# A change to a kernel

A Trainium2 kernel in raw Bass. Each change is traced through the code before it is run; then its result is given, and at the end why.

## The inputs

From the reference program:

~~~python
D_MODEL = 2048
BATCH = 1
SEQ = 256
DEPTH = 2
HEAD_DIM = 128
A_WIDTH = D_MODEL // 2
A_GROUPS = A_WIDTH // 128
CHUNK = 128
B_HEADS = (D_MODEL // 2) // HEAD_DIM
B_WIDTH = B_HEADS * HEAD_DIM
DILATED_PAIRS = ((128, 1), (512, 4), (2048, 16))
ATT_BLOCK = 128
C_HEADS = D_MODEL // HEAD_DIM
C_WIDTH = C_HEADS * HEAD_DIM
D_FF = 4 * D_MODEL
N_EVEN = (DEPTH + 1) // 2
N_ODD = DEPTH // 2
RMS_EPS = 1e-6
LN_EPS = 1e-5
kernel_name = "hybrid_gmlp_dilated_stickbreak_trunk"
_drawn_inputs = setup_inputs
def setup_inputs(seed: int = 0) -> dict:
    key = jax.random.key(seed)
    ks = jax.random.split(key, 16)
    f32 = jnp.float32
    def nrm(k, shape, scale):
        return jax.random.normal(k, shape, f32) * scale
    def gain(k, shape):
        return 1.0 + 0.02 * jax.random.normal(k, shape, f32)
    return {
        "x": jax.random.normal(ks[0], (BATCH, SEQ, D_MODEL), f32),
        "norm_pre_mix": gain(ks[1], (DEPTH, D_MODEL)),
        "norm_post_mix": gain(ks[2], (DEPTH, D_MODEL)),
        "norm_pre_ffn": gain(ks[3], (DEPTH, D_MODEL)),
        "norm_post_ffn": gain(ks[4], (DEPTH, D_MODEL)),
        "ab_w_in": nrm(ks[5], (N_EVEN, D_MODEL, 2 * A_WIDTH + 3 * B_WIDTH), D_MODEL ** -0.5),
        "sgu_ln_g": gain(ks[6], (N_EVEN, A_WIDTH)),
        "sgu_ln_b": nrm(ks[7], (N_EVEN, A_WIDTH), 0.02),
        "sgu_w": nrm(ks[8], (N_EVEN, A_GROUPS, CHUNK, CHUNK), CHUNK ** -0.5),
        "sgu_b": 1.0 + nrm(ks[9], (N_EVEN, A_GROUPS, CHUNK), 0.1),
        "ab_w_out": nrm(ks[10], (N_EVEN, A_WIDTH + B_WIDTH, D_MODEL), (A_WIDTH + B_WIDTH) ** -0.5),
        "sb_w_in": nrm(ks[11], (N_ODD, D_MODEL, 3 * C_WIDTH), D_MODEL ** -0.5),
        "sb_w_out": nrm(ks[12], (N_ODD, C_WIDTH, D_MODEL), C_WIDTH ** -0.5),
        "ffn_w1": nrm(ks[13], (DEPTH, D_MODEL, D_FF), D_MODEL ** -0.5),
        "ffn_w2": nrm(ks[14], (DEPTH, D_FF, D_MODEL), D_FF ** -0.5),
    }
def setup_inputs(seed=0):
    import zlib
    import numpy as np
    out = dict(_drawn_inputs(seed))
    spreads = {}
    factors = {'norm_post_mix': 2.941,
     'norm_pre_ffn': 3.245,
     'norm_post_ffn': 10.363,
     'sgu_ln_g': 6.931,
     'sgu_ln_b': 7.124}
    for name, (base, spread) in spreads.items():
        noise = np.random.default_rng([zlib.crc32(name.encode()), seed]).standard_normal(out[name].shape)
        drawn = base * np.exp(spread * noise) if base else spread * noise
        out[name] = __import__('jax').numpy.asarray(drawn.astype(out[name].dtype))
    for name, factor in factors.items():
        out[name] = (out[name] * factor).astype(out[name].dtype)
    return out
~~~

## The kernel

This version passes the check below. Parts that the changes do not touch are left out, as marked.

~~~python
from contextlib import ExitStack
import numpy as np
import concourse.bass as bass
from concourse import mybir
F32 = mybir.dt.float32
F32R = mybir.dt.float32r
ALU = mybir.AluOpType
ACT = mybir.ActivationFunctionType
AX = mybir.AxisListType
P = 128
T = 256
TB = T // P
D = 2048
KT = D // P
NC = 512
TICKS = KT // 2
QUARTERS = 4
# ... lines 18 to 22 left out
X_BANK = (6, 7, 4, 5, 2, 3, 6, 7)
DFF = 4 * D
FGROUPS = DFF // D
HG = 4
# ... lines 27 to 31 left out
TRI = 3 * P
FAR = 1e30
ROW_HALVES = [(b, slice(h * D // 2, (h + 1) * D // 2)) for b in range(TB) for h in range(2)]
# ... lines 35 to 58 left out
def trunk_kernel(nc, x_in, pre_mix, post_mix, pre_ffn, post_ffn, ab_w_in, ln_g, ln_b, sgu_w, sgu_b,
                 ab_w_out, sb_w_in, sb_w_out, ffn_w1, ffn_w2, shapes, out):
    ctx = ExitStack()
    with ctx:
        def sb(name, shape, dt=F32):
            return ctx.enter_context(nc.sbuf_tensor(name, shape, dt))
        def sem(name):
            return ctx.enter_context(nc.semaphore(name))
        x_sb = sb("x_sb", [P, TB, D])
        y_sb = sb("y_sb", [P, TB, D])
        act_pair = sb("act_pair", [P, KT, 2, T], F32R)
        hid_hi = sb("hid_hi", [P, KT, T], F32R)
        hid_lo = sb("hid_lo", [P, KT, T], F32R)
        w_raw = sb("w_raw", [P, QUARTERS, 4, NC])
        w_hi = sb("w_hi", [P, RING, 2, NC], F32R)
        w_lo = sb("w_lo", [P, RING, 2, NC], F32R)
        gpost = sb("gpost", [P, D])
        cst = sb("cst", [P, 3 * TRI + 3 * P])
        gpre = sb("gpre", [P, 4 * KT])
        qT = sb("qT", [P, HG, T])
        kT = sb("kT", [P, HG, T])
        v_sb = sb("v_sb", [P, TB, NC])
# ... lines 81 to 83 left out
        zs = sb("zs", [P, HG, TRI])
        tmp = sb("tmp", [P, HG, TRI])
        ssy = sb("ssy", [P, TB, 4])
        ssx = sb("ssx", [P, TB, 2])
# ... lines 88 to 90 left out
        rs_bc = sb("rs_bc", [P, T])
        bn = sb("bn", [P, TB, 2, 6])
        bna = sb("bna", [P, TB, 2])
        mx = sb("mx", [P, 2, HG])
        den = sb("den", [P, 2, HG])
        rden = sb("rden", [P, 2, HG])
        ps = ctx.enter_context(nc.psum_tensor("ps", [P, 8, 512], F32))
        ident = cst[:, 0:P]
        far_c, count_c, mask_c = (cst[:, 3 * P + i * TRI:3 * P + (i + 1) * TRI] for i in range(3))
        act_hi, act_lo = act_pair[:, :, 0, :], act_pair[:, :, 1, :]
        va_n = y_sb[:, 0, :].rearrange("p (b c) -> p b c", b=TB)
        uT = y_sb[:, 1, :].rearrange("p (f t) -> p f t", t=T)
# ... lines 103 to 105 left out
        gain_rows = tmp[0:4 * KT, HG - 1, 0:P]
        q_flat, k_flat = (t[:, :, :].rearrange("p h t -> p (h t)").rearrange("p (b n) -> p b n", b=TB)
                          for t in (qT, kT))
        relu_tok, sq_tok, sq_T = q_flat, k_flat, qT
        q_tok, k_tok = k_flat, y_sb[:, 0, 0:T * HG].rearrange("p (b n) -> p b n", b=TB)
        junk = tmp[:, 0:HG, :].rearrange("p h c -> p (h c)")
        junk_x = zs[:, 0:HG, :].rearrange("p h c -> p (h c)")
        gated = [junk[:, i * 512:(i + 1) * 512].rearrange("p (g t) -> p g t", t=T) for i in (1, 2)]
# ... lines 114 to 116 left out
        s_x = [sem(f"s_x{i}") for i in range(8)]
        s_zero = sem("s_zero")
        s_id = sem("s_id")
        s_cst = sem("s_cst")
        s_row0 = sem("s_row0")
        s_rows = sem("s_rows")
        s_sguw = sem("s_sguw")
        s_sgub = sem("s_sgub")
        s_bias = sem("s_bias")
        raw_landed = [sem(f"raw_landed{i}") for i in range(QUARTERS)]
        s_kt = [sem(f"s_kt{i}") for i in range(3)]
        s_even = {t: sem(f"s_even{t}") for t in (2, 4, 6)}
        s_kt_hi = sem("s_kt_hi")
        s_kt_lo = sem("s_kt_lo")
        s_gp = sem("s_gp")
        s_out = sem("s_out")
        hi_ready = sem("hi_ready")
        lo_ready = sem("lo_ready")
        pe_ticks = sem("pe_ticks")
        s_block0 = sem("s_block0")
        post_done = sem("post_done")
        act_post = sem("act_post")
        s_tril = sem("s_tril")
        s_half = sem("s_half")
        s_warm = sem("s_warm")
        s_mean = sem("s_mean")
        s_pow = sem("s_pow")
        s_prepT = sem("s_prepT")
        s_prep = sem("s_prep")
        s_ssx = sem("s_ssx")
        s_ssy = sem("s_ssy")
        s_yg = sem("s_yg")
        s_ysum = sem("s_ysum")
        s_yl = sem("s_yl")
        s_xupd = sem("s_xupd")
# ... lines 152 to 157 stand in the diff
        s_elo = sem("s_elo")
        s_y0 = sem("s_y0")
        f_relu, f_sq, f_turned, f_hi, f_half = (sem(n) for n in ("f_relu", "f_sq", "f_turned", "f_hi", "f_half"))
        s_ln = sem("s_ln")
        s_mix, s_sgt, s_gate, s_ghi, s_glo = (sem(n) for n in ("s_mix", "s_sgt", "s_gate", "s_ghi", "s_glo"))
        s_turned = sem("s_turned")
        s_sc = sem("s_sc")
        s_zs = sem("s_zs")
        s_sm = sem("s_sm")
        s_ex = sem("s_ex")
        s_pn = sem("s_pn")
        s_pT = sem("s_pT")
        s_pc = sem("s_pc")
        s_ab = sem("s_ab")
        s_sp = sem("s_sp")
        s_sums = sem("s_sums")
        s_sphi = sem("s_sphi")
        s_splo = sem("s_splo")
        s_S = sem("s_S")
        s_e = sem("s_e")
        s_a = sem("s_a")
        s_o = sem("s_o")
        s_ohi = sem("s_ohi")
        s_olo = sem("s_olo")
        block = ctx.enter_context(nc.Block())
        @block.sync
        def _(sp):
            def load_quarter(u, q, w, k0, col):
                if not (isinstance(u, int) and u == 0):
                    sp.wait_ge(lo_ready, 8 * u + (2 * q - 6))
                src = w[bass.ds(k0 + 4 * P * q, 4 * P), bass.ds(col, NC)].rearrange("(k p) n -> p k n", p=P)
                sp.dma_start(w_raw[:, q, :, :], src).then_inc(raw_landed[q], 16)
            def load_unit(u, w, k0, col):
                for q in range(QUARTERS):
                    load_quarter(u, q, w, k0, col)
            def load_out(u0, w):
                at = 0
                for u, s in OUT_ORDER:
                    if s % 2 == 0:
                        sp.wait_ge(lo_ready, 8 * u0 + 2 * at - 6)
                        src = w[4 * P * (s // 2):4 * P * (s // 2 + 1), u * NC:(u + 1) * NC]
                        sp.dma_start(w_raw[:, at % 4, :, :], src.rearrange("(k p) n -> p k n", p=P)
                                     ).then_inc(raw_landed[at % 4], 16)
                        at += 1
            def load_gain(gain, layer, free_after):
                sp.wait_ge(post_done, free_after)
                sp.dma_start(gpost[:, :], gain[layer:layer + 1, :].partition_broadcast(P)
                             ).then_inc(s_gp, 16)
            def load_ffn(u0, layer):
                w1, w2 = ffn_w1[layer], ffn_w2[layer]
                with sp.Fori(0, FGROUPS - 1) as g:
                    with sp.Fori(0, 4) as j:
                        load_unit(u0 + 8 * g + j, w1, 0, (4 * g + j) * NC)
                    with sp.Fori(0, 4) as j:
                        load_unit(u0 + 8 * g + 4 + j, w2, g * D, j * NC)
                load_gain(post_ffn, layer, u0 + 1)
                g = FGROUPS - 1
                with sp.Fori(0, 4) as j:
                    load_unit(u0 + 8 * g + j, w1, 0, (4 * g + j) * NC)
                with sp.Fori(0, 4) as j:
                    load_unit(u0 + 8 * g + 4 + j, w2, g * D, j * NC)
            def load_x(i):
                cols = slice(i * D // 8, (i + 1) * D // 8)
                sp.dma_start(x_sb[:, :, cols], x_in[0][:, cols].rearrange("(b p) d -> p b d", p=P)
                             ).then_inc(s_x[i], 16)
            def load_first(kt, signal):
                sp.dma_start(w_raw[:, 0, kt, :], ab_w_in[0][P * kt:P * (kt + 1), 2 * NC:3 * NC]).then_inc(signal, 16)
            def load_tick(t, signal):
                src, at = ab_w_in[0][2 * P * t:2 * P * (t + 1), 2 * NC:3 * NC], 2 * (t % 2)
# ... lines 227 to 233 stand in the diff
            load_first(3, raw_landed[0])
            for t in range(2, TICKS):
                load_x(t)
                load_tick(t, raw_landed[t // 2] if t % 2 else s_even[t])
            sp.dma_start(sgu_nat, sgu_w[0].rearrange("g i j -> i g j")).then_inc(s_sguw, 16)
            sp.dma_start(lng_b, ln_g[0:1, :].partition_broadcast(P)).then_inc(s_sgub, 16)
            sp.dma_start(lnb_b, ln_b[0:1, :].partition_broadcast(P)).then_inc(s_sgub, 16)
            load_unit(1, ab_w_in[0], 0, 3 * NC)
            sp.dma_start(cst[:, P:], shapes[:, :]).then_inc(s_cst, 16)
            for u, c in ((2, 0), (3, 1)):
                load_unit(u, ab_w_in[0], 0, c * NC)
            sp.wait_ge(s_prepT, 4)
            sp.dma_start(v_sb[:, :, :].rearrange("p b n -> p (b n)"),
                         sgu_b[0:1].rearrange("o g i -> o (g i)").partition_broadcast(P)).then_inc(s_bias, 16)
            with sp.Fori(0, 2) as g:
                for i in range(3):
                    load_unit(4 + 3 * g + i, ab_w_in[0], 0, (4 + 2 * i + g) * NC)
            load_gain(post_mix, 0, 5)
            load_out(U_OUT0, ab_w_out[0])
            load_ffn(U_FFN0, 0)
            with sp.Fori(0, L1_GROUPS) as g:
                for i in range(3):
                    load_unit(U_IN1 + 3 * g + i, sb_w_in[0], 0, (4 * i + g) * NC)
            load_gain(post_mix, 1, U_IN1)
            load_out(U_OUT1, sb_w_out[0])
            load_ffn(U_FFN1, 1)
            def store(b, first, end, done):
                sp.wait_ge(s_xupd, 2 * X_PARTS * 3 + done)
                cols = slice(first * D // (2 * X_PARTS), end * D // (2 * X_PARTS))
                sp.dma_start(out[0, b * P:(b + 1) * P, cols], x_sb[:, b, cols]).then_inc(s_out, 16)
            stores = ((0, 0, 4, 2), (0, 4, 8, 4), (1, 0, 4, 6), (1, 4, 6, 7), (1, 6, 7, 8), (1, 7, 8, 9))
            for b, first, end, done in stores:
                store(b, first, end, done)
# ... lines 267 to 272 stand in the diff
            pool.wait_ge(s_zero, 1)
            nc.gpsimd.affine_select(out=ident, in_=ident, compare_op=ALU.not_equal, fill=1.0, base=0,
                                    pattern=[[-1, P]], channel_multiplier=1).then_inc(s_id, 1)
            pool.wait_ge(s_half, 1)
            done = 0
            def power(cols):
                nonlocal done
                done += 1
                pool.wait_ge(s_mean, done)
                nc.gpsimd.tensor_tensor(rst[:, cols], rst[:, cols], neg_half[:, 0:cols.stop - cols.start], ALU.pow
                                        ).then_inc(s_pow, 1)
            rs_y0, rs_y1, rs_x, rs_ln = slice(2, 3), slice(3, 4), slice(6, 8), slice(8, 10)
            power(rs_x)
            pool.wait_ge(s_sguw, 16)
            nc.gpsimd.affine_select(out=sgu_nat, in_=sgu_nat, compare_op=ALU.is_ge, fill=0.0, base=0,
                                    pattern=[[0, GROUPS], [-1, P]], channel_multiplier=1).then_inc(s_tril, 1)
            power(rs_ln)
            for layer in range(LAYERS):
                for cols in (rs_y0, rs_y1, rs_x):
                    power(cols)
                pool.wait_ge(s_xupd, 2 * X_PARTS * (2 * layer + 1))
                nc.gpsimd.memset(y_sb[:, :, :], 0.0).then_inc(s_y0, 1)
                for cols in (rs_y0, rs_y1, rs_x) if layer == 0 else (rs_y0, rs_y1):
                    power(cols)
        @block.scalar
        def _(act):
            def conv(u, t):
                if isinstance(u, int) and u == 0 and t in s_even:
                    act.wait_ge(s_even[t], 16)
                else:
                    act.wait_ge(raw_landed[t // 2], 16 * (u + 1))
                if not (isinstance(u, int) and 8 * u + t < RING):
                    act.wait_ge(pe_ticks, 8 * u + (t - RING + 1))
                h = 2 * (t % 2)
                nc.scalar.activation(w_hi[:, t % RING, :, :], w_raw[:, t // 2, h:h + 2, :], ACT.Copy
# ... lines 308 to 327 left out
            def split_pair(k, j, part):
                for i in range(2):
                    kt = 2 * j + i
                    last = nc.scalar.activation(act_hi[:, kt, part], ps[:, X_BANK[j], i * T + part.start:i * T + part.stop],
                                                ACT.Copy, scale=gpre[:, k * KT + kt:k * KT + kt + 1])
                return last
            def split_block0(k, part):
                act.wait_ge(s_tr0, 2 * k - 1 + part)
                for j in ((0, 1), (2,))[part]:
                    last = split_pair(k, j, slice(0, P))
                last.then_inc(s_ehi0, 1)
            def evacuate(k, j):
                act.wait_ge(s_tr, 8 * k + j + 1)
                part = slice(P, T) if k and j < 3 else slice(0, T)
                split_pair(k, j, part).then_inc(s_ehi, 1)
# ... lines 343 to 349 left out
            def first_fill():
                def first_kt(kt, landed, done):
                    act.wait_ge(landed, 16)
                    nc.scalar.activation(w_hi[:, kt // 2, kt % 2, :], w_raw[:, 0, kt, :], ACT.Copy).then_inc(done, 1)
                first_kt(0, s_kt[0], s_kt_hi)
                first_kt(1, s_kt[1], hi_ready)
                first_kt(2, s_kt[2], s_kt_hi)
                act.wait_ge(s_prep, 1)
                act.wait_ge(s_ehi, 1)
# ... lines 359 to 372 left out
            def squares_x_half(k, i):
# ... lines 374 to 376 left out
                else:
                    for semaphore in (s_x[4:8] if i % 2 else s_x[0:4]):
# ... lines 379 to 381 left out
                nc.scalar.activation(junk_x[:, 0:D // 2], x_sb[:, b, half], ACT.Square,
                                     accum_out=ssx[:, b, i % 2:i % 2 + 1]).then_inc(s_ssx, 1)
            def square_y(src, c, b):
                junk_free()
                squares[1] += 1
                nc.scalar.activation(junk[:, 2 * NC:3 * NC], src, ACT.Square, accum_out=ssy[:, b, c:c + 1]
# ... lines 388 to 407 left out
            def l0_copy_pT(n):
                act.wait_ge(s_pT, n + 1)
                b = 2 * (n % 2)
                nc.scalar.activation(tmp[:, b:b + 2, :], ps[:, 4 + b:6 + b, 0:TRI], ACT.Copy).then_inc(s_pc, 1)
            def o_hi(n, b, tile):
                act.wait_ge(s_o, n + 1)
                nc.scalar.activation(hid_hi[:, bass.ds(tile, 2), :],
                                     ps[:, 6 + b, :].rearrange("p (h t) -> p h t", t=T), ACT.Copy).then_inc(s_ohi, 1)
# ... lines 416 to 418 left out
            def l1_logs(b, grp):
                pair = 2 * grp + b
                z, t = zs[:, 2 * b:2 * b + 2, :], tmp[:, 2 * b:2 * b + 2, :]
# ... lines 422 to 427 left out
            def l1_soft_hi(b, grp):
# ... lines 429 to 431 left out
                nc.scalar.activation(soft_hi[:, :, :], tmp[:, 2 * b:2 * b + 2, :], ACT.Copy).then_inc(s_sphi, 1)
# ... lines 433 to 444 left out
            def sum_squares_psum(u0, c):
                for b in range(TB):
# ... lines 447 to 449 left out
            def out_phase(u0, extras, k):
# ... lines 451 to 462 left out
                transition(k, u0 + 4, [ps[:, b, :] for b in range(TB)], ready)
            def ffn(u0, layer):
                f0 = 16 * layer
                def squares_of(g, j):
# ... lines 467 to 471 left out
                    for b in range(TB):
# ... lines 473 to 475 left out
                    act.wait_ge(f_relu, f + 1)
                    nc.scalar.activation(sq_tok, relu_tok, ACT.Square).then_inc(f_sq, 1)
                def split_hi(g, j):
                    act.wait_ge(f_turned, f0 + 4 * g + (j + 1))
                    for i in range(0, 4, 2):
                        nc.scalar.activation(hid_hi[:, 4 * j + i:4 * j + i + 2, :], sq_T[:, i:i + 2, :], ACT.Copy
                                             ).then_inc(f_hi, 1)
                def group_up(g):
                    for j in range(4):
                        unit(u0 + 8 * g + j, lambda: squares_of(g, j), {3: [lambda: split_hi(g, j - 1)]} if j else None)
                def group_down(g):
                    unit(u0 + 8 * g + 4, nothing, {3: [lambda: split_hi(g, 3)]})
                    with act.Fori(1, 4) as j:
                        unit(u0 + 8 * g + 4 + j, nothing)
                group_up(0)
                group_down(0)
                with act.Fori(1, FGROUPS - 1) as g:
                    group_up(g)
                    group_down(g)
                group_up(FGROUPS - 1)
                total = [junk[:, b * NC:(b + 1) * NC] for b in range(TB)]
                u = u0 + 8 * (FGROUPS - 1) + 4
                def ready(b, j=3):
                    act.wait_ge(s_ysum, 8 * layer + 2 * j + b + 1)
                for j in range(3):
                    def post(j=j):
                        for b in range(TB):
                            ready(b, j)
                            square_y(total[b], j, b)
                    unit(u + j, post, {3: [lambda: split_hi(FGROUPS - 1, 3)]} if j == 0 else None)
                for t in range(1, 4):
                    conv_at(u + 3, t)
                transition(2 * layer + 2, u + 4, total, ready)
# ... lines 509 to 515 stand in the diff
            nc.scalar.activation(gpre[:, 0:KT], ps[:, 0, 0:KT], ACT.Copy).then_inc(s_prep, 1)
            first_fill()
            for i, (g, l) in enumerate(((pre_ffn, 0), (pre_mix, 1), (pre_ffn, 1))):
                load_gain_rows(i + 1, g, l, s_rows)
            def gelu_v(j):
                unit_finished(j)
                act.wait_ge(s_pow, 1)
                for b in range(TB):
                    last = nc.scalar.activation(va_n[:, b, j * NC:(j + 1) * NC], ps[:, 2 * j + b, :], ACT.Gelu,
                                                scale=rst[:, 6 + b:7 + b])
                last.then_inc(act_post, 1)
            def gelu_u(j):
                unit_finished(2 + j)
                for b in range(TB):
                    last = nc.scalar.activation((q_flat, k_flat)[j][:, b, :], ps[:, 2 * j + b, :], ACT.Gelu,
                                                scale=rst[:, 6 + b:7 + b])
                last.then_inc(act_post, 1)
            def gate_hi(m):
                act.wait_ge(s_gate, m + 1)
                nc.scalar.activation(hid_hi[:, 2 * m:2 * m + 2, :],
                                     gated[m % 2], ACT.Copy).then_inc(s_ghi, 1)
            def small_parts():
                act.wait_ge(s_prepT, 2)
                nc.scalar.activation(gpre[:, KT:4 * KT], ps[:, 5, KT:4 * KT], ACT.Copy).then_inc(s_prep, 1)
                act.wait_ge(s_prepT, 4)
                act.wait_ge(s_ssx, 4)
                nc.scalar.activation(sgu_wT, ps[:, 6:8, :].rearrange("p b (g i) -> p (b g) i", i=P), ACT.Copy
                                     ).then_inc(s_prep, 1)
            unit(0, lambda: gelu_v(0), first=4)
            unit(1, lambda: gelu_v(1), {6: [small_parts]})
            for j in range(2):
                unit(2 + j, lambda j=j: gelu_u(j))
            qkv_group(4, {t: [lambda m=m: gate_hi(m)] for m, t in enumerate(GATE_HI)})
            qkv_group(7, l0_extras(0))
# ... lines 550 to 560 left out
        def _(dve):
# ... lines 562 to 566 left out
            def conv(u, t):
                dve.wait_ge(hi_ready, 8 * u + (t + 1))
                h = 2 * (t % 2)
                nc.vector.tensor_tensor(w_lo[:, t % RING, :, :], w_raw[:, t // 2, h:h + 2, :],
                                        w_hi[:, t % RING, :, :].bitcast(F32), ALU.subtract).then_inc(lo_ready, 1)
            def conv_at(u, t):
                if t < 4:
                    conv(u, t + 4)
                elif not (isinstance(u, int) and u == UNITS - 1):
                    conv(u + 1, t - 4)
            def unit(u, post, extras=None, first=1):
                for t in range(first, TICKS):
                    for f in (extras or {}).get(t, []):
                        f()
                    conv_at(u, t)
                post()
                for f in (extras or {}).get(TICKS, []):
                    f()
                if not (isinstance(u, int) and u == UNITS - 1):
                    conv(u + 1, 4)
            def unit_finished(u):
                dve.wait_ge(pe_ticks, 8 * u + 8)
            def rsqrt(dst, src, scale, eps):
                nc.vector.tensor_scalar(dst, src, scale, eps, ALU.mult, ALU.add).then_inc(s_mean, 1)
                powers[0] += 1
                dve.wait_ge(s_pow, powers[0])
            def raise_power(ins):
                ins.then_inc(s_mean, 1)
                powers[0] += 1
                return powers[0]
            def update_x(k, b, power, parts):
                dve.wait_ge(s_pow, power)
                dve.wait_ge(s_yl, 2 * k - 1 + b)
                for i in parts:
                    update_cols(b, slice(i * D // X_PARTS, (i + 1) * D // X_PARTS))
            def update_cols(b, cols):
                nc.vector.scalar_tensor_tensor(x_sb[:, b, cols], y_sb[:, b, cols], rst[:, 2 + b:3 + b],
                                               x_sb[:, b, cols], ALU.mult, ALU.add).then_inc(s_xupd, 1)
            def split_pair(k, j, part):
                for i in range(2):
                    kt = 2 * j + i
                    last = nc.vector.scalar_tensor_tensor(
                        act_lo[:, kt, part], ps[:, X_BANK[j], i * T + part.start:i * T + part.stop],
                        gpre[:, k * KT + kt:k * KT + kt + 1], act_hi[:, kt, part].bitcast(F32), ALU.mult, ALU.subtract)
                return last
            def split_block0(k):
                dve.wait_ge(s_ehi0, 2 * k - 1)
                split_pair(k, 0, slice(0, P)).then_inc(s_elo0, 1)
            def evacuate(k, j):
                dve.wait_ge(s_ehi, 8 * k + j + 1)
                part = slice(P, T) if k and j == 0 else slice(0, T)
                split_pair(k, j, part).then_inc(s_elo, 1)
            def fill(k, u):
                for j in range(1, 8):
                    if 2 <= j < 5:
                        conv(u, j)
                    evacuate(k, j)
                    if j == 5:
                        mean_x(k)
            def first_fill():
                def first_kt(kt, converted, n, done):
                    dve.wait_ge(converted, n)
                    nc.vector.tensor_tensor(w_lo[:, kt // 2, kt % 2, :], w_raw[:, 0, kt, :],
                                            w_hi[:, kt // 2, kt % 2, :].bitcast(F32), ALU.subtract).then_inc(done, 1)
                first_kt(0, s_kt_hi, 1, s_kt_lo)
                evacuate(0, 0)
                first_kt(1, hi_ready, 1, lo_ready)
                first_kt(2, s_kt_hi, 2, s_kt_lo)
                evacuate(0, 1)
                first_kt(3, hi_ready, 2, lo_ready)
                for j in (2, 3):
                    evacuate(0, j)
                    conv(0, j)
                for j in range(4, TICKS):
                    conv(0, j)
                    evacuate(0, j)
            def mean_x(k):
                dve.wait_ge(s_ssx, 4 * (k + 1))
                chain(nc.vector.tensor_reduce(rst[:, 4:6], ssx[:, :, :], AX.X, ALU.add))
                return raise_power(nc.vector.tensor_scalar(rst[:, 6:8], rst[:, 4:6], 1.0 / D, RMS_EPS,
                                                           ALU.mult, ALU.add))
            def turn(dst, src, squares):
                for n in squares:
                    tp, fq = n // 4, n % 4
                    rows = src[32 * tp:32 * tp + 32, :, :].rearrange("p b (h q f) -> p b h q f", h=4, q=4)
                    cols = dst[32 * fq:32 * fq + 32, :, :].rearrange("p h (b q t) -> p b h q t", b=TB, q=4)
# ... lines 653 to 711 left out
            def l0_less_max(grp):
                dve.wait_ge(s_sm, 4 * grp + 2)
                for i, z in enumerate(halves(zs)):
                    m = mx[:, i, :].unsqueeze(2).broadcast_to([P, HG, z.shape[2]])
                    nc.vector.tensor_tensor(z, z, m, ALU.subtract).then_inc(s_sm, 1)
            def l0_count(grp):
                dve.wait_ge(s_ex, grp + 1)
                chain(nc.vector.tensor_tensor(zs[:, :, :], zs[:, :, :],
                                              count_c.unsqueeze(1).broadcast_to([P, HG, TRI]), ALU.mult))
            def l0_normalise(grp):
# ... lines 722 to 724 left out
                for i, z in enumerate(halves(zs)):
                    m = rden[:, i, :].unsqueeze(2).broadcast_to([P, HG, z.shape[2]])
                    nc.vector.tensor_tensor(z, z, m, ALU.mult).then_inc(s_pn, 1)
            def o_lo(n, b, tile):
                dve.wait_ge(s_ohi, n + 1)
                nc.vector.tensor_tensor(hid_lo[:, bass.ds(tile, 2), :], ps[:, 6 + b, :].rearrange("p (h t) -> p h t", t=T),
# ... lines 731 to 738 left out
            def l1_softplus(b, grp):
                dve.wait_ge(s_ab, 6 * grp + 3 * b + 3)
                t = tmp[:, 2 * b:2 * b + 2, :]
                nc.vector.scalar_tensor_tensor(t, zs[:, 2 * b:2 * b + 2, :], 0.0, t, ALU.max, ALU.add).then_inc(s_sp, 1)
            def l1_exponent(b, grp):
                dve.wait_ge(s_S, 2 * grp + (b + 1))
                for z, sums in ((zs[:, 2 * b:2 * b + 2, 0:T], ps[:, 6, :]), (zs[:, 2 * b:2 * b + 2, T:TRI], ps[:, 7, 0:T])):
                    last = nc.vector.tensor_tensor(z, z, sums.rearrange("p (h t) -> p h t", h=2), ALU.add)
                last.then_inc(s_e, 1)
            def l1_soft_lo(b, grp):
                dve.wait_ge(s_sphi, 2 * grp + (b + 1))
                nc.vector.tensor_tensor(soft_lo[:, :, :], tmp[:, 2 * b:2 * b + 2, :], soft_hi[:, :, :].bitcast(F32), ALU.subtract
# ... lines 751 to 756 left out
            def qkv_group(u, extras, q_plan, scores):
                def scaled(i, dst, factor=None):
                    unit_finished(u + i)
                    for b in range(TB):
# ... lines 761 to 767 left out
                extras = merged(extras, turns(q_plan, qT, q_tok), k_turns,
                                {24: [lambda h=h: scores(h) for h in range(HG)]})
# ... lines 770 to 772 left out
            def out_phase(u0, extras, k):
                def post(c, t):
                    dve.wait_ge(pe_ticks, 8 * u0 + t)
                    dve.wait_ge(s_gp, 16 * k)
                    cols = slice(c * NC, (c + 1) * NC)
# ... lines 778 to 792 left out
                def take(b, step):
                    if step:
                        cols = slice(3 * NC, 4 * NC)
# ... lines 796 to 799 left out
            def ffn(u0, layer):
# ... lines 801 to 816 left out
                def add_y(g, j):
# ... lines 818 to 820 left out
                    ys = y_sb[:, :, j * NC:(j + 1) * NC]
# ... lines 822 to 833 left out
                k = 2 * layer + 2
                total = [junk[:, b * NC:(b + 1) * NC] for b in range(TB)]
                def complete(j, b):
                    if j:
                        dve.wait_ge(s_ssy, 8 * (k - 1) + 2 * (j - 1) + b + 1)
                    nc.vector.tensor_tensor(total[b], y_sb[:, b, j * NC:(j + 1) * NC], ps[:, 2 * (j % 2) + b, :],
                                            ALU.add).then_inc(s_ysum, 1)
                    dve.wait_ge(s_ysum, 8 * layer + 2 * j + b + 1)
                def gained(j, b):
                    dve.wait_ge(s_gp, 16 * k)
                    cols = slice(j * NC, (j + 1) * NC)
                    return nc.vector.tensor_tensor(y_sb[:, b, cols], total[b], gpost[:, cols], ALU.mult)
                for j in range(3):
                    def post(j=j):
                        unit_finished(u3 + j)
                        dve.wait_ge(post_done, u3 + j)
                        for b in range(TB):
                            complete(j, b)
                        gained(j, 0)
                        gained(j, 1).then_inc(post_done, 1)
                    unit(u3 + j, post, turned(FGROUPS - 1, 3) if j == 0 else None)
                for t in range(1, 4):
                    conv_at(u3 + 3, t)
                def take(b, step):
                    if step == 0:
                        if b == 0:
                            dve.wait_ge(s_block0, k)
                            dve.wait_ge(post_done, u3 + 3)
                        else:
                            unit_finished(u3 + 3)
                        complete(3, b)
                    else:
                        gained(3, b).then_inc(s_yl, 1)
# ... lines 867 to 877 stand in the diff
                for b in range(TB):
                    last = nc.vector.bn_stats(bn[:, b, j, :], va_n[:, b, j * NC:(j + 1) * NC])
                last.then_inc(post_done, 1)
            def layernorm_v(step):
                if step == 0:
                    dve.wait_ge(post_done, 2)
                    for b in range(TB):
                        chain(nc.vector.bn_aggr(bna[:, b, :], bn[:, b, :, :]))
                    rsqrt(rst[:, 8:10], bna[:, :, 1], 1.0, LN_EPS)
                    for b in range(TB):
                        nc.vector.tensor_scalar(va_n[:, b, :], va_n[:, b, :], bna[:, b, 0:1], rst[:, 8 + b:9 + b],
                                                ALU.subtract, ALU.mult).then_inc(s_ln, 1)
                else:
                    dve.wait_ge(s_ln, step + 1)
                    dve.wait_ge(s_sgub, 32)
                    g = (lng_b if step == 1 else lnb_b).unsqueeze(1).broadcast_to([P, TB, A_W])
                    nc.vector.tensor_tensor(va_n, va_n, g, ALU.mult if step == 1 else ALU.add).then_inc(s_ln, 1)
            def turn_u(j):
                dve.wait_ge(act_post, 3 + j)
            def turns_u(j):
                dst, src = uT[:, 4 * j:4 * j + 4, :], (q_flat, k_flat)[j]
                plan = turns({t: 4 for t in range(1, 5)}, dst, src)
                return {**plan, 4: [lambda: turn(dst, src, range(12, 16)).then_inc(post_done, 1)]}
            mixed = junk[:, 0:512].rearrange("p (g c i) -> p g c i", g=2, i=P)
            def gate(m):
                dve.wait_ge(s_mix, m + 1)
                dve.wait_ge(post_done, 4)
                dve.wait_ge(s_bias, 16)
                if m:
                    dve.wait_ge(s_gate, m)
                bias = sgu_bb[:, 2 * m:2 * m + 2, :].unsqueeze(2).broadcast_to([P, 2, TB, P])
                nc.vector.tensor_tensor(mixed, ps[:, 6 + m % 2, :].rearrange("p (g c i) -> p g c i", g=2, i=P), bias,
                                        ALU.add).then_inc(s_sgt, 1)
                dve.wait_ge(s_sgt, m + 1)
                nc.vector.tensor_tensor(gated[m % 2], junk[:, 0:512].rearrange("p (g t) -> p g t", t=T),
# ... lines 913 to 935 left out
        def _(pe):
            def mm(dst, lhsT, rhs, start, stop):
                return nc.tensor.matmul(dst, lhsT, rhs, start=start, stop=stop, skip_group_check=True)
            def tick_tokens(buf, s, slot, hi, lo, ready, hi_done=()):
                pe.wait_ge(lo_ready, ready)
                for i in range(2):
                    kt = 2 * s + i
                    for b in range(TB):
                        dst, tok = ps[:, 2 * buf + b, :], slice(b * P, (b + 1) * P)
                        if b not in hi_done:
                            mm(dst, hi[:, kt, tok], w_hi[:, slot, i, :], kt == 0, False)
                        mm(dst, hi[:, kt, tok], w_lo[:, slot, i, :], False, False)
                        last = mm(dst, lo[:, kt, tok], w_hi[:, slot, i, :], False, kt == KT - 1)
                last.then_inc(pe_ticks, 1)
            def closing_ticks(buf, u, k):
                for b in range(TB):
                    for s in range(4, TICKS):
                        if b == 0:
                            pe.wait_ge(lo_ready, 8 * u + s + 1)
                        if b == 1 and s == 7 and k < 4:
                            pe.wait_ge(s_xupd, 2 * X_PARTS * (k - 1) + 1)
                            for j in range(2):
                                last = transpose_pair(j, 0)
                            last.then_inc(s_tr0, 1)
                        for i in range(2):
                            kt = 2 * s + i
                            dst, tok, slot = ps[:, 2 * buf + b, :], slice(b * P, (b + 1) * P), s % RING
                            mm(dst, hid_hi[:, kt, tok], w_hi[:, slot, i, :], False, False)
                            mm(dst, hid_hi[:, kt, tok], w_lo[:, slot, i, :], False, False)
                            last = mm(dst, hid_lo[:, kt, tok], w_hi[:, slot, i, :], False, kt == KT - 1)
                        if b == 1:
                            last.then_inc(pe_ticks, 1)
                    if b == 0:
                        last.then_inc(s_block0, 1)
            def first_ticks():
                def products(s, i, act, w):
                    for b in range(TB):
                        last = mm(ps[:, b, :], act[:, 2 * s + i, b * P:(b + 1) * P], w[:, s, i, :],
                                  s == 0 and i == 0 and act is act_hi and w is w_hi, False)
                    return last
                def first_pair(j):
                    pe.wait_ge(s_x[j], 16)
# ... lines 978 to 992 stand in the diff
                products(0, 1, act_lo, w_hi)
                pe.wait_ge(lo_ready, 1)
                products(0, 1, act_hi, w_lo).then_inc(pe_ticks, 1)
                pe.wait_ge(s_kt_hi, 2)
                pe.wait_ge(s_ehi, 2)
                products(1, 0, act_hi, w_hi)
                pe.wait_ge(s_kt_lo, 2)
                products(1, 0, act_hi, w_lo)
                late_transposes(0, 1)
                pe.wait_ge(hi_ready, 2)
                products(1, 1, act_hi, w_hi)
                pe.wait_ge(s_elo, 2)
                for i in range(2):
                    products(1, i, act_lo, w_hi)
                late_transposes(0, 2)
                pe.wait_ge(lo_ready, 2)
                products(1, 1, act_hi, w_lo).then_inc(pe_ticks, 1)
                pe.wait_ge(hi_ready, 3)
                pe.wait_ge(s_ehi, 3)
                for i in range(2):
                    products(2, i, act_hi, w_hi)
                pe.wait_ge(s_elo, 3)
                for i in range(2):
                    products(2, i, act_lo, w_hi)
                pe.wait_ge(lo_ready, 3)
                for i in range(2):
                    last = products(2, i, act_hi, w_lo)
                last.then_inc(pe_ticks, 1)
            def opening_ticks(k, u, buf):
                for s in range(2):
                    pe.wait_ge(hi_ready, 8 * u + s + 1)
                    pe.wait_ge(s_ehi, 8 * k + s + 1)
                    for i in range(2):
                        mm(ps[:, 2 * buf + 1, :], act_hi[:, 2 * s + i, P:T], w_hi[:, s, i, :], s == 0 and i == 0, False)
                pe.wait_ge(lo_ready, 8 * u + 1)
                pe.wait_ge(s_elo, 8 * k + 1)
                for i in range(2):
                    mm(ps[:, 2 * buf + 1, :], act_hi[:, i, P:T], w_lo[:, 0, i, :], False, False)
                    last = mm(ps[:, 2 * buf + 1, :], act_lo[:, i, P:T], w_hi[:, 0, i, :], False, False)
                last.then_inc(pe_ticks, 1)
                pe.wait_ge(lo_ready, 8 * u + 2)
                for i in range(2):
                    for b in range(TB):
                        mm(ps[:, 2 * buf + b, :], act_hi[:, 2 + i, b * P:(b + 1) * P], w_lo[:, 1, i, :], False, False)
                late_transposes(k, 1)
                pe.wait_ge(s_elo, 8 * k + 2)
                for i in range(2):
                    for b in range(TB):
                        last = mm(ps[:, 2 * buf + b, :], act_lo[:, 2 + i, b * P:(b + 1) * P], w_hi[:, 1, i, :], False, False)
                last.then_inc(pe_ticks, 1)
            def unit(u, buf, hi=act_hi, lo=act_lo, fresh=None, extras=None, before=None, closing=None):
# ... lines 1044 to 1062 left out
            def transpose_pair(j, b):
                for i in range(2):
                    kt = 2 * j + i
                    last = nc.tensor.transpose(ps[:, X_BANK[j], i * T + b * P:i * T + (b + 1) * P],
                                               x_sb[:, b, kt * P:(kt + 1) * P], ident)
                return last
            def transposes(k, u):
# ... lines 1070 to 1074 left out
                def block0_hi(s):
                    for i in range(2):
                        mm(ps[:, 0, :], act_hi[:, 2 * s + i, 0:P], w_hi[:, s, i, :], s == 0 and i == 0, False)
# ... lines 1078 to 1085 left out
                block0_lo(w_lo, act_hi, lo_ready, 8 * u + 1)
                transpose_pair(3, 0)
                if k != 2:
                    block0_lo(w_hi, act_lo, s_elo0, k)
# ... lines 1090 to 1094 left out
                if k == 2:
                    block0_lo(w_hi, act_lo, s_elo0, k)
                updated(1, 0)
                for j in (0, 1):
                    transpose_pair(j, 1).then_inc(s_tr, 1)
# ... lines 1100 to 1103 left out
                for j in (2, 3):
                    transpose_pair(j, 1).then_inc(s_tr, 1)
# ... lines 1106 to 1109 left out
            def late_transposes(k, s):
                if k == 0:
                    pairs = (s + 1,) if s < 7 else ()
                    if pairs:
                        pe.wait_ge(s_x[s + 1], 16)
# ... lines 1115 to 1118 left out
                for j in pairs:
# ... lines 1120 to 1123 left out
                    transpose_pair(j, 1).then_inc(s_tr, 1)
            def l0_scores(grp):
# ... lines 1126 to 1130 left out
                for h in range(HG):
                    mm(ps[:, 4 + h, 0:P], qT[:, h, 0:P], kT[:, h, 0:P], True, True)
                    mm(ps[:, 4 + h, P:TRI], qT[:, h, P:T], kT[:, h, :], True, True).then_inc(s_sc, 1)
            def l0_pT(grp):
                pe.wait_ge(s_pn, 2 * grp + 2)
                for h in range(HG):
                    for c in range(3):
                        last = nc.tensor.transpose(ps[:, 4 + h, c * P:(c + 1) * P], zs[:, h, c * P:(c + 1) * P], ident)
                    if h % 2:
                        last.then_inc(s_pT, 1)
            def values(b, w):
                for i in range(2):
                    vh = slice((2 * b + i) * P, (2 * b + i + 1) * P)
                    mm(ps[:, 6 + b, i * T:(i + 1) * T], v_sb[:, 0, vh], w[:, i, 0:T], i == 0, False)
                    last = mm(ps[:, 6 + b, i * T + P:(i + 1) * T], v_sb[:, 1, vh], w[:, i, T:TRI], False, True)
                last.then_inc(s_o, 1)
            def l0_values(grp):
                pe.wait_ge(s_pc, 2 * grp + 2)
                for b in range(2):
                    values(b, tmp[:, 2 * b:2 * b + 2, :])
            def l0_extras(grp):
                return {0: [lambda: l0_scores(grp)], 8: [lambda: l0_pT(grp)], 10: [lambda: l0_values(grp)]}
            def l1_scores(grp):
                pe.wait_ge(s_turned, grp + 3)
                pe.wait_ge(s_olo, 2 * grp + 4)
                for h in range(HG):
                    mm(ps[:, 4 + h, 0:T], kT[:, h, 0:P], qT[:, h, :], True, True)
                    mm(ps[:, 4 + h, T:TRI], kT[:, h, P:T], qT[:, h, P:T], True, True).then_inc(s_sc, 1)
            def l1_suffix(b, grp):
# ... lines 1160 to 1165 left out
                early_q1 = early.rearrange("p (h t) -> p h t", h=2)[:, :, P:T]
                late = ps[:, 7, 0:T]
                suffix_r, ones_r = sum_mats[:, 0:P], sum_mats[:, P:2 * P]
                for z, first in ((soft_hi, True), (soft_lo, False)):
                    mm(early, suffix_r, z[:, :, 0:T], first, False)
                    mm(early_q1, ones_r, z[:, :, T:TRI], False, not first)
                    last = mm(late, suffix_r, z[:, :, T:TRI], first, not first)
# ... lines 1173 to 1226 left out
            warm_up(3, T)
            pe.wait_ge(s_id, 1)
            pe.wait_ge(s_row0, 16)
            nc.tensor.transpose(ps[:, 0, 0:KT], gain_rows[0:KT], ident[0:KT, 0:KT]).then_inc(s_prepT, 1)
            def small_parts():
                pe.wait_ge(s_rows, 48)
                nc.tensor.transpose(ps[:, 5, 0:4 * KT], gain_rows, ident[0:4 * KT, 0:4 * KT]).then_inc(s_prepT, 1)
                pe.wait_ge(s_tril, 1)
                for g in range(GROUPS):
                    last = nc.tensor.transpose(ps[:, 6 + g // 4, (g % 4) * P:(g % 4 + 1) * P], sgu_nat[:, g, :], ident)
                    if g % 4 == 3:
                        last.then_inc(s_prepT, 1)
            def mix(m):
# ... lines 1240 to 1244 left out
                for i in range(2):
                    g = 2 * m + i
                    for c in range(TB):
                        last = mm(ps[:, 6 + m % 2, i * T + c * P:i * T + (c + 1) * P],
# ... lines 1249 to 1270 left out
_INS = ['x', 'norm_pre_mix', 'norm_post_mix', 'norm_pre_ffn', 'norm_post_ffn', 'ab_w_in', 'sgu_ln_g', 'sgu_ln_b',
        'sgu_w', 'sgu_b', 'ab_w_out', 'sb_w_in', 'sb_w_out', 'ffn_w1', 'ffn_w2']
_OUT = ((1, T, D), 'float32')
# ... lines 1274 to 1289 left out
~~~

## The check

Each version is built for the chip and then run in the instruction-level simulator with its race detector on. The run must end, and the outputs must be finite and agree with the reference within bounds. A version can fail by a data race, a semaphore race, a deadlock, NaN or inf, wrong values, a read of memory that it has not written, or a refusal by the build. The simulator fills memory that was never written with NaN and refuses most reads of bytes that still belong to an earlier tile. The race detector takes semaphore waits and drains, with what follows from them, as order. Queue order serves between TensorE's matmuls and transposes, except in the row-tile case below; on another engine it does not order a compute instruction's write after an earlier compute instruction's read, whatever the distance. It also counts as data races, when nothing orders them, two engines on one PSUM bank and 32-partition quadrant, reads included; two matmuls from different row tiles of one tiling mode into one bank and quadrant; and two Pool instructions in which different Q7 cores both read or both write the same 16 partitions, the cores being counted from each operand's start partition. A wait on an engine's compute instruction covers its earlier compute instructions. Most reads of SBUF or PSUM bytes last written under another tensor's name are refused, padding included.

## Change 1, to the kernel above

~~~diff
--- before.py
+++ after.py
@@ -152,6 +152,8 @@
         s_dve = sem("s_dve")
         s_tr = sem("s_tr")
         s_tr0 = sem("s_tr0")
+        s_tr_first = sem("s_tr_first")
+        s_ehi_first = sem("s_ehi_first")
         s_ehi0 = sem("s_ehi0")
         s_elo0 = sem("s_elo0")
         s_ehi = sem("s_ehi")
@@ -227,7 +229,6 @@
                 sp.dma_start(w_raw[:, t // 2, at:at + 2, :], src.rearrange("(k p) n -> p k n", p=P)
                              ).then_inc(signal, 16)
             load_x(0)
-            load_first(0, s_kt[0])
             load_first(1, s_kt[1])
             load_x(1)
             load_first(2, s_kt[2])
@@ -267,6 +268,7 @@
             sp.wait_ge(s_out, 16 * len(stores))
         @block.gpsimd
         def _(pool):
+            pool.dma_start(tmp[0:KT, HG - 1, 0:P], pre_mix[0].rearrange("(k p) -> k p", p=P)).then_inc(s_row0, 16)
             nc.gpsimd.memset(rs_bc[:, :], 0.0).then_inc(s_warm, 1)
             nc.gpsimd.memset(neg_half[:, :], -0.5).then_inc(s_half, 1)
             nc.gpsimd.memset(ident, 0.0).then_inc(s_zero, 1)
@@ -509,7 +511,7 @@
             def load_gain_rows(i, g, l, signal):
                 act.dma_start(tmp[i * KT:(i + 1) * KT, HG - 1, 0:P], g[l].rearrange("(k p) -> k p", p=P)
                               ).then_inc(signal, 16)
-            load_gain_rows(0, pre_mix, 0, s_row0)
+            act.dma_start(w_raw[:, 0, 0, :], ab_w_in[0][0:P, 2 * NC:3 * NC]).then_inc(s_kt[0], 16)
             act.wait_ge(s_half, 1)
             nc.scalar.activation(warm[:, :], neg_half[:, :], ACT.Gelu)
             act.wait_ge(s_prepT, 1)
@@ -867,11 +869,11 @@
                         dve.wait_ge(s_yl, 2 * k - 1 + b)
                 transition(k, u3 + 4, take)
             dve.wait_ge(s_prep, 1)
-            dve.wait_ge(s_tr, 1)
             for i in range(2):
+                dve.wait_ge((s_tr_first, s_tr)[i], 1)
                 last = nc.vector.tensor_scalar(act_hi[:, i, :], ps[:, X_BANK[0], i * T:(i + 1) * T], gpre[:, i:i + 1], None,
                                                ALU.mult)
-            last.then_inc(s_ehi, 1)
+                last.then_inc((s_ehi_first, s_ehi)[i], 1)
             first_fill()
             def stats_v(j):
                 dve.wait_ge(act_post, j + 1)
@@ -978,15 +980,21 @@
                     for b in range(TB):
                         last = transpose_pair(j, b)
                     last.then_inc(s_tr, 1)
-                first_pair(0)
+                pe.wait_ge(s_x[0], 16)
+                for i in range(2):
+                    for b in range(TB):
+                        last = nc.tensor.transpose(ps[:, X_BANK[0], i * T + b * P:i * T + (b + 1) * P],
+                                                   x_sb[:, b, i * P:(i + 1) * P], ident)
+                    last.then_inc((s_tr_first, s_tr)[i], 1)
                 warm_up(2, P)
-                pe.wait_ge(s_ehi, 1)
+                pe.wait_ge(s_ehi_first, 1)
                 pe.wait_ge(s_kt_hi, 1)
                 products(0, 0, act_hi, w_hi)
                 pe.wait_ge(s_kt_lo, 1)
                 products(0, 0, act_hi, w_lo)
                 pe.wait_ge(s_elo, 1)
                 products(0, 0, act_lo, w_hi)
+                pe.wait_ge(s_ehi, 1)
                 first_pair(1)
                 pe.wait_ge(hi_ready, 1)
                 products(0, 1, act_hi, w_hi)
~~~

### Trace

1. The diff, hunk by hunk.
 - Semaphores: `s_tr_first` and `s_ehi_first` are added.
 - Sync queue: `load_first(0, s_kt[0])` is removed.
 - Pool queue: a DMA into `tmp[0:KT, HG - 1, 0:P]` is added as the first instruction, with `s_row0` +16.
 - ACT queue: `load_gain_rows(0, pre_mix, 0, s_row0)` is replaced by a DMA of `ab_w_in[0][0:P, 2*NC:3*NC]` into `w_raw[:, 0, 0, :]`, with `s_kt[0]` +16.
 - DVE: the single `dve.wait_ge(s_tr, 1)` becomes one wait per `i` (`s_tr_first`, then `s_tr`). The increments become `s_ehi_first`, then `s_ehi`. It reads `ps[:, X_BANK[0], ...]` and writes `act_hi[:, i, :]`.
 - PE: `first_pair(0)` is unrolled to four transposes into `X_BANK[0]`, signalling `s_tr_first` after `i=0` and `s_tr` after `i=1`. The wait on `s_ehi` moves below `products(0, 0, ...)`, and `s_ehi_first` takes its old place.

2. Semaphore space. Two names are added to a kernel whose printed list runs to roughly ninety or a hundred; the Trainium skill (its overview page) gives 256 hardware semaphores on the core, of which some are reserved. The count closes inside that.

3. The moved weight load. Does `w_raw[:, 0, 0, :]` still hold the right rows before it is read? `load_first(kt, signal)` with `kt=0` copies `ab_w_in[0][0:P, 2*NC:3*NC]` to `w_raw[:, 0, 0, :]`, and the ACT DMA has the same source, destination and +16. The reader is `first_kt(0, s_kt[0], s_kt_hi)`, with `act.wait_ge(landed, 16)`. Exactly one +16 reaches `s_kt[0]`, so the wait means the whole transfer. DVE reads the same bytes after `s_kt_hi` 1, which follows that ACT activation. Later loads into quarter 0 wait on `lo_ready`, which comes after the conversions. The ordering holds.

4. The moved gain load. `pre_mix[0]` as `(k p) -> k p` is [16, 128] and lands in `tmp[0:16, 3, 0:128]`, the rows that `load_gain_rows(0, ...)` filled before. PE waits `pe.wait_ge(s_row0, 16)` before transposing `gain_rows[0:KT]`. The other gain rows go to partitions 16 to 63 under `s_rows`. A Pool DMA is legal here, and nothing printed ahead of it writes `tmp`. The Pool memsets that follow write `rs_bc`, `neg_half` and `ident`, all different tensors. No overlap turns up here.

5. Counts on `s_tr`, `s_ehi` and the new pair. For the first pair, the PE loop runs `i=0`: two transposes, `s_tr_first` to 1; `i=1`: two transposes, `s_tr` to 1. DVE runs `i=0`: wait `s_tr_first` 1, increment `s_ehi_first` to 1; `i=1`: wait `s_tr` 1, increment `s_ehi` to 1. So `s_tr` and `s_ehi` each still take one increment for pair 0. `evacuate(0, 0)` on DVE waits `s_ehi` 1, and ACT's `first_fill` waits the same value before its part of the fill. All later thresholds such as `8 * k + j + 1` keep their meaning.

6. Is there a cycle? PE issues all four transposes after `s_x[0]` without waiting on DVE. DVE needs `s_prep` 1, which needs ACT, which needs `s_prepT` 1, the PE gain transpose fed by `s_row0` from the Pool queue. PE then waits `s_ehi_first` 1, raised by DVE from `s_tr_first`. `s_kt_lo` comes from DVE after `s_kt_hi`. `evacuate(0, 0)` raises `s_elo` after `s_ehi` 1, which DVE itself raises earlier. No printed link points backwards, so no hang appears here.

7. Operands of the early products. `products(0, 0, act_hi, w_hi)` reads `act_hi[:, 0, tok]`, written by the DVE instruction for `i=0` and covered by `s_ehi_first` 1. `products(0, 0, act_lo, w_hi)` waits `s_elo` 1, which is raised by the last of both `split_pair` writes. `products(0, 1, act_hi, w_hi)` comes after the new `pe.wait_ge(s_ehi, 1)`. Reads of `act_hi` are ordered.

8. PSUM bank of the split first pair. The columns are `i * T + b * P`: for `i=0`, 0 to 255; for `i=1`, 256 to 511. Both use `X_BANK[0]`, which is 6. As fp32, 512 columns are 2 KiB, so the two halves fill one single bank, on all 128 partitions and all four quadrants. The old DVE loop waited `s_tr` 1, raised on the last of four transposes, so PE had finished with bank 6 before DVE read it.

9. Can DVE now read bank 6 while PE still writes it? The new sequence on PE is:
 - transpose `i=0, b=0` to columns 0:128;
 - transpose `i=0, b=1` to columns 128:256, `s_tr_first` +1;
 - transpose `i=1, b=0` to columns 256:384;
 - transpose `i=1, b=1` to columns 384:512, `s_tr` +1.
 DVE, for `i=0`, waits `s_prep` 1 and `s_tr_first` 1, then `nc.vector.tensor_scalar(act_hi[:, 0, :], ps[:, 6, 0:256], ...)`. `s_tr_first` covers the first two transposes only. `s_prep` 1 derives from the gain transpose into bank 0, which is printed ahead of the point where `first_ticks` can be called and covers nothing of pair 0. DVE's wait on `s_tr` comes only at `i=1`, after the read has issued.

10. Does anything hold the `i=1` transposes back until that read is done? Between `s_tr_first` and the transposes for `i=1`, the PE stream has no wait; `pe.wait_ge(s_ehi_first, 1)` stands after both and after `warm_up(2, P)`. So DVE's read of bank 6, columns 0:256, and the PE writes of bank 6, columns 256:512, have no order in either direction. Disjoint columns do not help: the Trainium skill's PSUM page says a TensorE write and a VectorE access to one bank and quadrant raise `PSUM_COLLISION` even at disjoint columns, and that guarding must be by bank and quadrant rather than by address. The check counts that pair as a data race.

11. The second DVE read, `i=1`, waits `s_tr` 1 and so follows all four transposes; it is clean. `evacuate(0, 0)` reads bank 6 after `s_ehi` 1 on the same engine, with no PE write to bank 6 pending from pair 0. `first_pair(1)` writes bank 7 and is unaffected. The bodies of `warm_up` and of line 974 to 977's surroundings are partly left out, but neither can place a wait between the printed transposes.

12. Weighing. The two moved DMAs, the counts and the product operands close. The one fault is the bank 6 overlap of step 10: it involves the first real pair of the kernel, lacks an ordering wait on every schedule, and is met before any output exists. A race detector working from waits should report it irrespective of timing. Deadlock and wrong values rank far below. The forecast is a data race by PSUM bank conflict between PE transposes of `i=1` and the DVE scaling of `i=0`.

Verdict before the run: it fails with a data race (chance of passing: 4 in 100).

### Result

The version failed with a data race.

~~~text
PsumBankConflict: PSUM bank conflict (core 0): DVE READ(ps) and the earlier PE WRITE(ps) both use PSUM bank 6, partitions 0-31, and nothing orders them: the earlier instruction is PE instruction #8 and engine DVE is only synchronized with PE instructions through #6.
Prior Instruction I-6786 :  PE Matmult out=[dt.float32@ps_set+3456:[[4096, 128], [1, 128]]] in=[dt.float32@cst_set:[[1536, 128], [1, 128]], dt.float32@x_sb_set+2176:[[4096, 128], [1, 128]]] start_tensor_calc=True stop_tensor_calc=True is_transpose=True tile_size=(128, 128) tile_position=(0, 0)  update:S[s_tr]++1
Current Instruction I-3669 : DVE TensorScalarPtr wait:S[s_tr_first]>=1 out=[dt.float32r@act_pair_set:[[8192, 128], [1, 256]]] in=[dt.float32@ps_set+3072:[[4096, 128], [1, 256]], dt.float32@gpre_set:[[64, 128], [1, 1]]] op0=AluOpType.mult reverse0=False op1=AluOpType.bypass reverse1=False apply_transpose=False is_tensor_scalar_addr=False is_scalar_tensor_tensor=False is_tensor_tensor_scan=False negate_second_output=False  update:S[s_ehi_first]++1
~~~

## Trying a fix

Step 10 found this. PE #8 writes `ps` offset 3456, bank 6 column 384, signalling `s_tr`; the DVE read starts at 3072, bank 6 column 0, and `s_tr_first` covers PE only through #6. The second pair of transposes must wait for `s_ehi_first`.

~~~diff
--- before.py
+++ after.py
@@ -983,4 +983,6 @@
                 pe.wait_ge(s_x[0], 16)
                 for i in range(2):
+                    if i:
+                        pe.wait_ge(s_ehi_first, 1)
                     for b in range(TB):
                         last = nc.tensor.transpose(ps[:, X_BANK[0], i * T + b * P:i * T + (b + 1) * P],
~~~

The DVE read for `i=0` raises `s_ehi_first`, so both later writes to bank 6 follow it. That read needs only `s_prep` and `s_tr_first`, both supplied by earlier PE work, so no cycle forms. Semaphore counts stay the same, and the later wait for `s_ehi_first` is merely redundant. The remaining risk is a fault hidden behind the first one, in the moved DMAs or left-out lines. Chance of passing: 90 in 100.

The patched version passed the check.

The pass confirms the added wait. The patch cures the fault in the simulator, and was not run on a chip. It gives up the overlap of the `i=1` transposes with the `i=0` scaling; `products(0, 0, act_hi, w_hi)` still need not wait for the `i=1` scaling. The try's "must wait for `s_ehi_first`" is too strong: keeping the `i=0` read behind `s_tr`, as before the change, or giving the halves different banks would also remove this conflict. Its "both supplied by earlier PE work" is not exact either: `s_prep` is raised by an ACT instruction, which waits for the PE gain transpose through `s_prepT`; that ACT instruction does not wait for the later transposes, so no cycle forms. No other printed place needs mending.

## Why change 1 failed

The rule, from the check and the PSUM page of the Trainium skill: two engines may not be unordered on one PSUM bank and 32-partition quadrant, whatever the columns.

Before the change, the single `dve.wait_ge(s_tr, 1)`, met only after the fourth transpose, kept DVE out of the bank until PE had finished the writes of pair 0 there.

On a chip, overlapping accesses would raise `PSUM_COLLISION`, and the PSUM page reports mostly wrong data for colliding reads; whether they overlap here is not run.

The trace in hindsight. The forecast of the trace was right. Step 10 decided it, on the bank arithmetic of step 8.

Step 3's "Later loads into quarter 0 wait on `lo_ready`" is too wide: `load_first(1, s_kt[1])` and its two followers go to quarter 0 without that wait, but fill other `kt` slices, so the conclusion holds.

Step 11's remark that the surroundings of lines 974 to 977 are partly left out is wrong: those lines are printed, and lines 978 to 992 stand in the diff. The body of `warm_up` is left out, but step 10 does not need it, since the call stands after all four printed transposes.

The patched version keeps the moved DMAs, the semaphore counts and the split waits, so the doubts of steps 3, 4, 5, 6 and 7 are settled for the simulator. No second fault was named.

To carry over. When one semaphore over a group of PE writes to PSUM is split so that another engine may start earlier, check whether the writes still to come use the same bank and quadrant as the early access; if they do, waits must order the two, for disjoint columns do not separate them.
